# A change to a kernel

A Trainium2 kernel in raw Bass for eight cores. Each change is traced through the code before it is run; then its result is given, and at the end why.

## The inputs

From the reference program:

~~~python
D_MODEL = 1024
BATCH = 8
SEQ = 2048
DEPTH = 4
DEC_BATCH = 128
DEC_SEQ = 4
PAST_LEN = 16384
PAGE_SIZE = 128
N_MIXERS = 2
N_CONV = (DEPTH + 1) // 2
N_POOL = DEPTH // 2
CONV_W = 3
POOL_WINDOWS = (2, 4, 8, 16)
N_POOL_GROUPS = len(POOL_WINDOWS)
POOL_GROUP = D_MODEL // N_POOL_GROUPS
POOL_HIST = max(POOL_WINDOWS) - 1
D_FF = 2816
N_NORMS = 6
EPS = 1e-6
kernel_name = "macaron_conv_pool_hybrid_step"
def setup_inputs(seed: int = 0) -> dict:
    key = jax.random.key(seed)
    ks = jax.random.split(key, 14)
    f32 = jnp.float32
    nrm = lambda k, shape, sc: jax.random.normal(k, shape, f32) * sc
    return {
        "x_prompt": nrm(ks[0], (BATCH, SEQ, D_MODEL), 1.0),
        "x_sample": nrm(ks[1], (DEC_BATCH, DEC_SEQ, D_MODEL), 1.0),
        "state_conv": nrm(ks[2], (N_CONV, DEC_BATCH, CONV_W - 1, D_MODEL), 1.0),
        "state_pool": nrm(ks[3], (N_POOL, DEC_BATCH, POOL_HIST, D_MODEL), 1.0),
        "norm_gains": 1.0 + nrm(ks[4], (DEPTH, N_NORMS, D_MODEL), 0.1),
        "ffn_w_gate": nrm(ks[5], (DEPTH, 2, D_MODEL, D_FF), D_MODEL ** -0.5),
        "ffn_w_up": nrm(ks[6], (DEPTH, 2, D_MODEL, D_FF), D_MODEL ** -0.5),
        "ffn_w_down": nrm(ks[7], (DEPTH, 2, D_FF, D_MODEL), D_FF ** -0.5),
        "conv_w_in": nrm(ks[8], (N_CONV, D_MODEL, 3 * D_MODEL), D_MODEL ** -0.5),
        "conv_kernel": nrm(ks[9], (N_CONV, CONV_W, D_MODEL), CONV_W ** -0.5),
        "conv_w_out": nrm(ks[10], (N_CONV, D_MODEL, D_MODEL), D_MODEL ** -0.5),
        "pool_w_group": nrm(ks[11], (N_POOL, N_POOL_GROUPS, POOL_GROUP, POOL_GROUP), POOL_GROUP ** -0.5),
        "pool_scale": 1.0 + nrm(ks[12], (N_POOL, D_MODEL), 0.1),
    }
~~~

## The kernel

This version passes the check below. Parts that the changes do not touch are left out, as marked.

~~~python
import collections
import numpy as np
import concourse.bass as bass
import concourse.mybir as mybir
from concourse.bass_utils import run_bass_kernel_spmd
F32 = mybir.dt.float32
BF16 = mybir.dt.bfloat16
AF = mybir.ActivationFunctionType
ALU = mybir.AluOpType
D = 1024
DFF = 2816
NCH = 8
NFC = 22
SEQ = 2048
NSQ = 16
NSM = NSQ * 4
NTOK = SEQ + NSM
TS = 424
NT = 5
LAST = NT - 1
NPL = SEQ - LAST * TS
HIST = 15
SW = NSQ * 19
NGU = 8
NDN = 8
GUW = 2048
DNW = 1024
SLOTW = GUW + DNW
GMAX = 6
NBIG = 7
NRS = 3
EPS = 1e-6
N_CORES = 8
N_LAYERS = 4
N_SLOTS = 4 * 44 + 2 * 11 + 2 * 1
TW = NCH * TS
TABLE_NS = 1283.0
LOAD_NS = 11000.0
def mm_ns(w):
    return 2.4 + w / 2.4
def dve_ns(n):
    return 160.0 + n / 0.96
def act_ns(n):
    return 172.0 + n / 1.2
def pool_ns(n):
    return 154.0 + 2.27 * n
class Prog:
    def __init__(self, nc):
        self.nc = nc
        self.eng = {}
        for name in ("pe", "act", "dve", "pool", "sp"):
            self.eng[name] = dict(sem=nc.alloc_semaphore("s_" + name), count=0, waited={}, ops=[])
# ... lines 53 to 55 left out
        self.final_tokens = {}
        self.free = {n: 0.0 for n in self.eng}
        self.est_w = collections.defaultdict(float)
        self.est_r = collections.defaultdict(float)
        self.est_q = collections.defaultdict(float)
        self.table = "silu"
    def dma_sem(self, name):
        s = self.nc.alloc_semaphore(name)
        self.dma_cnt[s.num] = 0
        return s
    def ready(self, reads, writes):
        t = 0.0
        for r in reads:
            t = max(t, self.est_w[r])
        for w in writes:
            t = max(t, self.est_w[w], self.est_r[w])
        return t
    def op(self, eng, fn, reads=(), writes=(), cost=500.0, dma_sem=None, final=False, table=None, queue=None):
        e = self.eng[eng]
        deps = {}
        def add(tok):
            if tok is None:
                return
            k = tok[0].num
            if k not in deps or deps[k][1] < tok[1]:
                deps[k] = tok
        for r in reads:
            add(self.lastw.get(r))
        for w in writes:
            add(self.lastw.get(w))
            for tok in self.readers.get(w, {}).values():
                add(tok)
        waits = []
        for k, (sem, val) in deps.items():
            if eng == "pe" and sem is e["sem"]:
                continue
            if e["waited"].get(k, 0) >= val:
                continue
            e["waited"][k] = val
            waits.append((sem, val))
        if dma_sem is not None:
            self.dma_cnt[dma_sem.num] += 16
            tok = (dma_sem, self.dma_cnt[dma_sem.num])
            inc = (dma_sem, 16)
        else:
            e["count"] += 1
            tok = (e["sem"], e["count"])
            inc = (e["sem"], 1)
        e["ops"].append((waits, fn, inc))
        start = max(self.free[eng], self.ready(reads, writes))
        if table is not None and table != self.table:
            self.table = table
            start = max(self.free[eng] + TABLE_NS, start)
        if dma_sem is not None:
            self.free[eng] = start + 60.0
        else:
            self.free[eng] = start + cost
        if eng == "pool" and dma_sem is None and cost > 600.0:
            self.free["dve"] = max(self.free["dve"], start) + 0.55 * cost
        end = start + cost + 60.0
        if queue is not None:
            begin = max(start, self.est_q[queue])
            self.est_q[queue] = begin + cost
            end = begin + cost + 2500.0
        for r in reads:
            self.readers.setdefault(r, {})[tok[0].num] = tok
            self.est_r[r] = max(self.est_r[r], end)
        for w in writes:
            self.lastw[w] = tok
            self.readers[w] = {}
            self.est_w[w] = end
            self.est_r[w] = 0.0
        if final:
            self.final_tokens[tok[0].num] = tok
        return tok
    def emit(self):
        nc = self.nc
        finals = list(self.final_tokens.values())
        class FirstWait:
            def __init__(self, h):
                self._h = h
                self._pend = None
            def __getattr__(self, name):
                attr = getattr(self._h, name)
                if not callable(attr):
                    return attr
                def g(*a, **k):
                    ins = attr(*a, **k)
                    if self._pend is not None and hasattr(ins, "_wait_ge"):
                        s_, v_ = self._pend
                        self._pend = None
                        ins._wait_ge(s_, v_)
                    return ins
                return g
        def replay(name, h):
            px = FirstWait(h)
            for waits, fn, inc in self.eng[name]["ops"]:
                for s, v in waits[:-1]:
                    h.wait_ge(s, v)
                px._pend = waits[-1] if waits else None
                ins = fn(px)
                assert px._pend is None
                ins.then_inc(inc[0], inc[1])
        with nc.Block() as block:
            @block.tensor
            def _(h):
                replay("pe", h)
            @block.scalar
            def _(h):
                replay("act", h)
            @block.vector
            def _(h):
                replay("dve", h)
            @block.gpsimd
            def _(h):
                replay("pool", h)
            @block.sync
            def _(h):
                replay("sp", h)
                for s, v in finals:
                    h.wait_ge(s, v)
class Chain:
    def __init__(self):
        self.items = collections.deque()
    def op(self, eng, fn, reads=(), writes=(), **kw):
        self.items.append(("ops", [(eng, fn, list(reads), list(writes), kw)]))
    def group(self, ops):
        self.items.append(("ops", ops))
    def mark(self, m):
        self.items.append(("mark", m))
    def need(self, m):
        self.items.append(("need", m))
    def call(self, fn):
        self.items.append(("call", fn))
    def take(self, box):
        self.items.append(("take", box))
class Sched:
    SLACK = {"pe": 0.0, "act": 1200.0, "dve": 3000.0, "pool": 3000.0, "sp": 4000.0}
    AHEAD = {"pe": -300.0, "act": 1500.0, "dve": 1500.0, "pool": 1500.0, "sp": 6000.0}
    def __init__(self, P):
        self.P = P
        self.chains = []
        self.done = set()
        self.floor = 0.0
        self.free_slots = None
    def now(self):
        return max(self.P.free["pe"], self.floor)
    def step(self, ch, forced):
        P = self.P
# ... lines 205 to 223 left out
        return True
    def pump(self):
        for ch in self.chains:
            while ch.items and self.step(ch, False):
                pass
        self.chains = [c for c in self.chains if c.items]
    def force(self):
        for ch in self.chains:
            if not ch.items:
                continue
            kind, what = ch.items[0]
            if (kind == "need" and what not in self.done) or (kind == "take" and not self.free_slots):
                continue
            self.floor = max(self.floor, self.start_of(ch))
            assert self.step(ch, True)
            self.pump()
            return
        assert False, [c.items[0] for c in self.chains if c.items]
    def require(self, marker):
        self.pump()
        while marker not in self.done:
            self.force()
    def flush(self):
        self.pump()
        while self.chains:
            self.force()
def build_program():
    nc = bass.Bass("TRN2", target_bir_lowering=False)
    P = Prog(nc)
    S = Sched(P)
    x_in = nc.dram_tensor("x_in", [NT, 128, TW], F32, kind="ExternalInput").ap()
    sconv = nc.dram_tensor("sconv", [2, 128, NCH * NSQ * 2], F32, kind="ExternalInput").ap()
    spool = nc.dram_tensor("spool", [2, 128, NCH * SW], F32, kind="ExternalInput").ap()
    sold = nc.dram_tensor("sold", [2, NSQ, HIST, D], F32, kind="ExternalInput").ap()
    wstream = nc.dram_tensor("wstream", [N_SLOTS, 128, SLOTW], F32, kind="ExternalInput").ap()
    params_d = nc.dram_tensor("params", [128, 256], F32, kind="ExternalInput").ap()
    y_o = nc.dram_tensor("y_o", [NT, 128, TW], F32, kind="ExternalOutput").ap()
    cs_p = nc.dram_tensor("cs_p", [2, 128, NCH * 2], F32, kind="ExternalOutput").ap()
    cs_s = nc.dram_tensor("cs_s", [2, 128, NCH * NSQ * 2], F32, kind="ExternalOutput").ap()
    ps_p = nc.dram_tensor("ps_p", [2, 128, NCH * HIST], F32, kind="ExternalOutput").ap()
    ps_n = nc.dram_tensor("ps_n", [2, 128, NCH * NSM], F32, kind="ExternalOutput").ap()
    ps_old = nc.dram_tensor("ps_old", [2, NSQ, HIST - 4, D], F32, kind="ExternalOutput").ap()
    xd = nc.dram_tensor("xd", [NT, 128, TW], F32, kind="Internal").ap()
    hT = nc.alloc_sbuf_tensor("hT", [128, NT, NCH, TS], BF16)
    acc = nc.alloc_sbuf_tensor("acc", [128, NBIG, TW], F32)
    accb = acc.bitcast(BF16).reshape([128, NBIG, 2, NCH, TS])
    acc4 = acc.reshape([128, NBIG, NCH, TS])
    ringg = nc.alloc_sbuf_tensor("ringg", [128, NGU, GUW], BF16)
    ringd = nc.alloc_sbuf_tensor("ringd", [128, NDN, DNW], BF16)
    gt = nc.alloc_sbuf_tensor("gt", [128, 2, GMAX, TS], BF16)
    sa = nc.alloc_sbuf_tensor("sa", [128, 2, TS], F32)
    rs = nc.alloc_sbuf_tensor("rs", [128, NRS, TS], F32)
    ssum = nc.alloc_sbuf_tensor("ssum", [128, 2, TS], F32)
    params = nc.alloc_sbuf_tensor("params_sb", [128, 256], F32)
    ones_bf = nc.alloc_sbuf_tensor("ones_bf", [128, 128], BF16)
    epst = nc.alloc_sbuf_tensor("epst", [128, 2], F32)
    ZW = 2 + NPL + NSQ * 6
    zfw = nc.alloc_sbuf_tensor("zf", [128, 2 * ZW], F32)
    zf = [zfw[:, i * ZW:(i + 1) * ZW] for i in range(2)]
    tbw = nc.alloc_sbuf_tensor("tbw", [128, 1024], F32)
    tb = tbw[:, 0:2 * TS].rearrange("p (i k) -> p i k", i=2)
    pw = tbw.bitcast(BF16)
    zc = nc.alloc_sbuf_tensor("zc", [128, NCH, 2], F32)
    poolh = nc.alloc_sbuf_tensor("poolh", [128, NCH, HIST], F32)
    samp = nc.alloc_sbuf_tensor("samp", [128, NCH * NSM], F32)
    psamp = samp[:, :].rearrange("p (c k) -> p c k", c=NCH)
    csamp = samp[:, 0:NCH * NSQ * 2].rearrange("p (c k) -> p c k", c=NCH)
    chist = samp[:, NCH * NSQ * 2:2 * NCH * NSQ * 2].rearrange("p (c k) -> p c k", c=NCH)
    invc = nc.alloc_sbuf_tensor("invc", [128, 4, 16], F32)
    tmpf = nc.alloc_sbuf_tensor("tmpf", [128, 2, 16], F32)
    psa = [nc.alloc_psum_tensor(f"psa{i}", [128, 512], F32) for i in range(4)]
    pso = [nc.alloc_psum_tensor(f"pso{i}", [128, 512], F32) for i in range(3)]
    pss = nc.alloc_psum_tensor("pss", [128, 512], F32)
    gu_sem = [P.dma_sem(f"gu{i}") for i in range(NGU)]
    dn_sem = [P.dma_sem(f"dn{i}") for i in range(NDN)]
    xl_sem = [P.dma_sem(f"xl{i}") for i in range(NBIG)]
    xst_sem = [P.dma_sem(f"xst{i}") for i in range(NBIG)]
    us_sem = [P.dma_sem(f"us{i}") for i in range(2)]
    misc_sem = P.dma_sem("misc")
    yl_sem = [P.dma_sem(f"yl{i}") for i in range(4)]
    misc2_sem = P.dma_sem("misc2")
    chist_sem = P.dma_sem("chist")
    csp_sem = P.dma_sem("csp")
    css_sem = P.dma_sem("css")
    psp_sem = P.dma_sem("psp")
    psn_sem = P.dma_sem("psn")
    h2h_sem = P.dma_sem("h2h")
    pw_sem = P.dma_sem("pw")
    cnt = {"psa": 0, "pso": 0, "q": 0, "chain": 0}
    def next_psa():
        i = cnt["psa"] % 4
        cnt["psa"] += 1
        return i
    def next_pso():
        i = cnt["pso"] % 3
        cnt["pso"] += 1
        return i
    SUBS = []
    for l in range(N_LAYERS):
        SUBS.append(("ffn", l, 0))
        SUBS.append(("conv" if l % 2 == 0 else "pool", l, 0))
        SUBS.append(("ffn", l, 1))
    HALVES = [tuple(range((NT + 1) // 2)), tuple(range((NT + 1) // 2, NT))]
    LATE = [tuple(range(NT // 2)), tuple(range(NT // 2, NT))]
    sets_of = [LATE if l % 2 and s_ else HALVES for kind, l, s_ in SUBS]
    wbase = []
    base = []
    order = []
    b_ = 0
    for si, (kind, l, s_) in enumerate(SUBS):
        wbase.append(b_)
        base.append(len(order))
        n = {"ffn": NFC, "conv": 11, "pool": 1}[kind]
        if kind != "pool":
            for _ in HALVES:
# ... lines 339 to 341 left out
    class Ring:
        def __init__(self, name, buf, n, lo, hi, sems, cost):
            self.name, self.buf, self.n, self.lo, self.hi, self.sems, self.cost = name, buf, n, lo, hi, sems, cost
            self.issued = 0
            self.rel = set()
            self.ptr = 0
        def issue_one(self, after=()):
            i = self.issued
            s = i % self.n
            P.op("pool", lambda g: g.dma_start(out=self.buf[:, s, :], in_=wstream[order[i], :, self.lo:self.hi]),
                 reads=list(after), writes=[(self.name, s)], dma_sem=self.sems[s], cost=self.cost, queue="sw")
            self.issued += 1
        def can(self):
            return self.issued < min(self.ptr + self.n, len(order))
        def release(self, idxs):
            self.rel.update(idxs)
            while self.ptr in self.rel:
                self.rel.discard(self.ptr)
                self.ptr += 1
            fill()
        def key(self, idx):
            return (self.name, idx % self.n)
    GU = Ring("gu", ringg, NGU, 0, GUW, gu_sem, 3600.0)
    DN = Ring("dn", ringd, NDN, GUW, SLOTW, dn_sem, 1800.0)
    def fill(after=()):
        while True:
            if GU.can() and (GU.issued <= DN.issued or not DN.can()):
                GU.issue_one(after)
            elif DN.can():
                DN.issue_one(after)
            else:
                return
    def wcols(idx, off, n=128):
        if off < GUW:
            return ringg[:, idx % NGU, off:off + n]
        return ringd[:, idx % NDN, off - GUW:off - GUW + n]
    acc_free = collections.deque(range(NBIG))
    S.free_slots = acc_free
    acc_n = {"freed": 0}
    def acc_take():
        if not acc_free:
            S.require(("accfree", acc_n["freed"]))
        return acc_free.popleft()
    def acc_give(a):
        acc_free.append(a)
        S.done.add(("accfree", acc_n["freed"]))
        acc_n["freed"] += 1
    def akeys(a, lo=0, hi=TW):
        return [("acc", a, c) for c in range(lo // TS, (hi - 1) // TS + 1)]
    def hkeys(t, cs=range(NCH)):
        return [("h", c, t) for c in cs]
    def okeys(box, cs=range(NCH)):
        return [("of", box, c) for c in cs]
    def gcol(l, n, c):
        return (l * 6 + n) * 8 + c
    def v4(ap):
        return ap.rearrange("p (s k) -> p s k", k=4)
    def npr_of(t):
        return TS if t < LAST else NPL
    def wid(t):
        return TS if t < LAST else NPL + NSM
    P.op("sp", lambda h: h.dma_start(out=params[:], in_=params_d), writes=[("params",)], dma_sem=misc_sem, cost=3000.0)
    P.op("dve", lambda v: v.memset(ones_bf[:], 1.0), writes=[("ones",)], cost=100.0)
    P.op("dve", lambda v: v.memset(epst[:, 0:1], EPS), writes=[("eps",)], cost=100.0)
    P.op("dve", lambda v: v.memset(epst[:, 1:2], 4.0 * EPS), writes=[("eps",)], cost=100.0)
    for g in range(4):
        w = 2 << g
        P.op("dve", lambda v, g=g, w=w: v.memset(invc[:, g, :], 1.0 / w), writes=[("invc", g)], cost=100.0)
        for i in range(min(w - 1, HIST)):
            P.op("dve", lambda v, g=g, i=i: v.memset(invc[:, g, i:i + 1], 1.0 / (i + 1)), writes=[("invc", g)], cost=100.0)
    amap = {}
    def ch_square(ch, src_fn, skeys_fn, t, fine=False):
        w = wid(t)
        if fine:
            for i in range(4):
                cs = range(i * 2, i * 2 + 2)
                ch.op("act", lambda a, i=i: a.activation(out=hT[:, t, i * 2:i * 2 + 2, 0:w], in_=src_fn(i), func=AF.Square),
                      reads=skeys_fn(cs), writes=hkeys(t, cs), cost=act_ns(2 * w))
            return
        for half in range(2):
            cs = range(half * 4, half * 4 + 4)
            ch.op("act", lambda a, half=half: a.activation(out=hT[:, t, half * 4:half * 4 + 4, 0:w], in_=src_fn(half), func=AF.Square),
                  reads=skeys_fn(cs), writes=hkeys(t, cs), cost=act_ns(4 * w))
    def ch_stats(ch, t, s, half):
        w = wid(t)
        hv = [hT[:, t, 2 * i:2 * i + 2, 0:w] for i in range(4)]
        sv = ssum[:, :, 0:w]
        kw = dict(cost=dve_ns(2 * w))
        ch.group([
            ("dve", lambda v: v.tensor_tensor(out=sv, in0=hv[0], in1=hv[1], op=ALU.add), hkeys(t), [("ssum",)], kw),
            ("dve", lambda v: v.tensor_tensor(out=sv, in0=sv, in1=hv[2], op=ALU.add), hkeys(t, (4, 5)) + [("ssum",)], [("ssum",)], kw),
            ("dve", lambda v: v.tensor_tensor(out=hv[0], in0=sv, in1=hv[3], op=ALU.add), hkeys(t, (6, 7)) + [("ssum",)], hkeys(t, (0, 1)), kw),
        ])
        def f(pe):
            for c in range(2):
                mm = pe.matmul(pss[:, 0:w], lhsT=ones_bf[:], rhs=hT[:, t, c, 0:w], start=(c == 0), stop=(c == 1))
            return mm
        sc = (4.0 if half else 1.0) / D
        ei = 1 if half else 0
        ch.group([
            ("pe", f, hkeys(t, (0, 1)) + [("ones",)], [("pss",)], dict(cost=2 * mm_ns(w))),
            ("act", lambda a: a.activation(out=pss[:, 0:w], in_=pss[:, 0:w], func=AF.Ln, scale=sc, bias=epst[:, ei:ei + 1]),
             [("pss",), ("eps",)], [("pss",)], dict(cost=act_ns(w) + 65.0, table="lnexp")),
            ("act", lambda a: a.activation(out=rs[:, s, 0:w], in_=pss[:, 0:w], func=AF.Exp, scale=-0.5),
             [("pss",)], [("rs", s)], dict(cost=act_ns(w), table="lnexp")),
        ])
    def ch_post(ch, l, n, t, s, A, X, half, keep=False):
        w = wid(t)
        ch_square(ch, lambda hf: acc4[:, A["a"], hf * 4:hf * 4 + 4, 0:w], lambda cs: okeys(A, cs), t)
        ch_stats(ch, t, s, half)
        for hf in range(2):
            for c in range(hf * 4, hf * 4 + 4):
                gc_ = gcol(l, n, c)
                ch.op("dve", lambda v, c=c, gc_=gc_: v.scalar_tensor_tensor(
                    out=acc4[:, A["a"], c, 0:w], in0=acc4[:, A["a"], c, 0:w], scalar=params[:, gc_:gc_ + 1], in1=rs[:, s, 0:w],
                    op0=ALU.mult, op1=ALU.mult),
                    reads=[("of", A, c), ("rs", s), ("params",)], writes=[("of", A, c)], cost=dve_ns(w) + 40.0)
            cs = range(hf * 4, hf * 4 + 4)
            eng = "dve"
            ch.op(eng, lambda g_, hf=hf: g_.tensor_tensor(
                out=acc4[:, X["a"], hf * 4:hf * 4 + 4, 0:w], in0=acc4[:, X["a"], hf * 4:hf * 4 + 4, 0:w],
                in1=acc4[:, A["a"], hf * 4:hf * 4 + 4, 0:w], op=ALU.add),
                reads=okeys(X, cs) + okeys(A, cs), writes=okeys(X, cs), cost=dve_ns(4 * w) if eng == "dve" else pool_ns(4 * w))
        if not keep:
            ch.call(lambda: acc_give(A["a"]))
    def ch_last(ch, l, n, t, s, A, X):
        w = wid(t)
        ch_square(ch, lambda i: acc4[:, A["a"], i * 2:i * 2 + 2, 0:w], lambda cs: okeys(A, cs), t, True)
        ch_stats(ch, t, s, True)
        for i in range(4):
            cs = range(i * 2, i * 2 + 2)
            for c in cs:
                gc_ = gcol(l, n, c)
                ch.op("dve", lambda v, c=c, gc_=gc_: v.scalar_tensor_tensor(
                    out=acc4[:, A["a"], c, 0:w], in0=acc4[:, A["a"], c, 0:w], scalar=params[:, gc_:gc_ + 1], in1=rs[:, s, 0:w],
                    op0=ALU.mult, op1=ALU.mult),
                    reads=[("of", A, c), ("rs", s), ("params",)], writes=[("of", A, c)], cost=dve_ns(w) + 40.0)
            ch.op("dve", lambda v, i=i: v.tensor_tensor(
                out=acc4[:, X["a"], i * 2:i * 2 + 2, 0:w], in0=acc4[:, X["a"], i * 2:i * 2 + 2, 0:w],
                in1=acc4[:, A["a"], i * 2:i * 2 + 2, 0:w], op=ALU.add),
                reads=okeys(X, cs) + okeys(A, cs), writes=okeys(X, cs), cost=dve_ns(2 * w))
            ch.op("sp", lambda h, i=i: h.dma_start(out=y_o[t, :, i * 2 * TS:(i * 2 + 2) * TS].rearrange("p (c k) -> p c k", c=2),
                                                   in_=acc4[:, X["a"], i * 2:i * 2 + 2, :]),
                  reads=okeys(X, cs), dma_sem=yl_sem[i], final=True, cost=5000.0)
    def ch_load(ch, t, src, after=None):
        X = {}
        ch.take(X)
        if src is x_in and t == 0 and after is None:
            for i, sem in enumerate((misc2_sem, None)):
                cs = range(i * 4, i * 4 + 4)
                ch.op("sp", lambda h, i=i: h.dma_start(
                    out=acc4[:, X["a"], i * 4:i * 4 + 4, :], in_=x_in[t, :, i * 4 * TS:(i + 1) * 4 * TS].rearrange("p (c k) -> p c k", c=4)),
                    writes=okeys(X, cs), dma_sem=sem or (lambda: xl_sem[X["a"]]), cost=5000.0 + 4500.0 * i)
            return X
        if after:
            ch.op("sp", lambda h: h.dma_start(out=acc4[:, X["a"], :, :], in_=src[t].rearrange("p (c k) -> p c k", c=NCH)),
                  reads=okeys(after), writes=okeys(X), dma_sem=lambda: xl_sem[X["a"]], cost=13000.0)
            return X
        ch.op("sp", lambda h: h.dma_start(out=acc4[:, X["a"], :, :], in_=src[t].rearrange("p (c k) -> p c k", c=NCH)),
              reads=[("xd", t)] if src is xd else [], writes=okeys(X), dma_sem=lambda: xl_sem[X["a"]], cost=LOAD_NS)
        return X
    def ch_store(ch, t, X, dst):
        ch.op("sp", lambda h: h.dma_start(out=dst[t].rearrange("p (c k) -> p c k", c=NCH), in_=acc4[:, X["a"], :, :]),
              reads=okeys(X), writes=[("xd", t)], dma_sem=lambda: xst_sem[X["a"]], final=dst is y_o, cost=10000.0)
    def ch_pre(ch, l, n, t, s, X):
        w = wid(t)
        ch_square(ch, lambda hf: acc4[:, X["a"], hf * 4:hf * 4 + 4, 0:w], lambda cs: okeys(X, cs), t)
        ch_stats(ch, t, s, False)
        for c in range(NCH):
            gc_ = gcol(l, n, c)
            ch.op("dve", lambda v, c=c, gc_=gc_: v.scalar_tensor_tensor(
                out=hT[:, t, c, 0:w], in0=acc4[:, X["a"], c, 0:w], scalar=params[:, gc_:gc_ + 1], in1=rs[:, s, 0:w],
                op0=ALU.mult, op1=ALU.mult),
                reads=[("of", X, c), ("rs", s), ("params",)], writes=[("h", c, t)], cost=dve_ns(w) + 40.0)
        ch.call(lambda: acc_give(X["a"]))
    def ch_pool(ch, l, si, t, s, A, X):
        j = l // 2
        npr = npr_of(t)
        W = HIST + npr
        UW = 2 * W
        smp = t == LAST
        U = [0, UW] if not smp else [0, 0]
        a_of = lambda: A["a"]
        A0 = 2 * UW if not smp else UW
        AW = 2 * max(W, SW)
        H = [A0 + AW, A0 + AW + 2 * SW]
        acf = lambda lo, n: acc[:, a_of(), lo:lo + n]
        pair = lambda lo, w_: acf(lo, 2 * w_).rearrange("p (i k) -> p i k", k=w_)
        zfl = lambda n, w_: zfw[:, 0:n].rearrange("p (i k) -> p i k", k=w_)
        aw = lambda lo, hi: [("of", A, c) for c in range(lo // TS, (hi - 1) // TS + 1)]
        uk = lambda i: ("pu", t, i)
        ak = ("pa", t)
# ... lines 534 to 539 left out
        if smp:
            for g in range(2):
                ch.op("sp", lambda h, g=g: h.dma_start(out=acf(H[g], 2 * SW), in_=spool[j, :, g * 2 * SW:(g + 1) * 2 * SW]),
                      writes=[hk(g)] + aw(H[g], H[g] + 2 * SW), dma_sem=us_sem[g], cost=3000.0)
        def windows(src, srck, dst2, tot, w, wn):
            sh = 1
            i = 0
            while sh < w:
                dst, dk = dst2[i % 2]
                lo = 2 * sh - 1
                ch.op("pool", lambda g_, dst=dst, src=src, lo=lo, sh=sh, tot=tot: g_.tensor_tensor(
                    out=dst()[:, :, lo:tot], in0=src()[:, :, lo:tot], in1=src()[:, :, lo - sh:tot - sh], op=ALU.add),
                    reads=srck, writes=dk, cost=pool_ns(2 * tot))
                src, srck = dst, dk
                sh *= 2
                i += 1
            return src, srck
        for g in range(4):
            w = 2 << g
# ... lines 559 to 574 left out
            WA = lambda: pair(A0, W)
            WB = lambda: zfl(UW, W)
# ... lines 577 to 623 left out
        for dc in range(NCH):
            g, dsub = dc // 2, dc % 2
            box = {}
            def fp(pe, g=g, dsub=dsub, box=box):
                for cc in range(2):
                    o_ = (g * 2 + cc) * 256 + dsub * 128
                    mm = pe.matmul(pso[box["io"]][:, 0:wid(t)], lhsT=pw[:, o_:o_ + 128], rhs=hT[:, t, 2 * g + cc, 0:wid(t)],
                                   start=(cc == 0), stop=(cc == 1))
                return mm
            sc = 240 + j * 8 + dc
            ch.items.append(("pool_out", (box, fp, g, dc, sc, t, a_of, wsk_all)))
        if smp:
            ch.op("sp", lambda h: h.dma_start(out=ps_n[j], in_=samp[:, :]),
                  reads=[("samp",), ("chist",)], dma_sem=psn_sem, final=True, cost=3000.0)
            ch.op("sp", lambda h: h.dma_start(out=ps_p[j], in_=poolh[:].rearrange("p c k -> p (c k)")),
                  reads=[("poolh", g) for g in range(4)], dma_sem=psp_sem, final=True, cost=3000.0)
    def resolve(keys):
        out = []
        for k in keys:
            out.append(("acc", k[1]["a"], k[2]) if k[0] == "of" else k)
        return out
    def lazy(kw):
        d = kw.get("dma_sem")
        return dict(kw, dma_sem=d()) if callable(d) else kw
    def start_of(ch):
        kind, what = ch.items[0]
        if kind != "ops":
            return 0.0
        eng, fn, reads, writes, kw = what[0]
        return max(P.ready(resolve(reads), resolve(writes)), P.free[eng]) - S.AHEAD[eng]
    S.start_of = start_of
    step0 = S.step
    def step(ch, forced):
        kind, what = ch.items[0]
        if kind == "take":
            if not acc_free:
                return False
            what["a"] = acc_free.popleft()
            ch.items.popleft()
            return True
        if kind == "pool_out":
            box, fp, g, dc, sc, t, a_of, wsk_all = what
            io = cnt["pso"] % 3
            reads = hkeys(t, (2 * g, 2 * g + 1)) + [("pw",)]
            if not forced:
                if P.ready(reads, [("pso", io)]) > S.now() - 300.0 or P.free["act"] > S.now() + 900.0:
                    return False
            box["io"] = next_pso()
            P.op("pe", fp, reads=reads, writes=[("pso", io)], cost=2 * mm_ns(wid(t)))
            a = a_of()
            P.op("act", lambda e, io=io, dc=dc, sc=sc, a=a: e.activation(out=acc4[:, a, dc, 0:wid(t)], in_=pso[io][:, 0:wid(t)], func=AF.Copy, scale=params[:, sc:sc + 1]),
                 reads=[("pso", io), ("params",)], writes=[("acc", a, dc)] + wsk_all, cost=act_ns(wid(t)) + 30.0)
            ch.items.popleft()
            return True
        if kind == "ops":
            ch.items[0] = ("ops", [(e_, f_, resolve(r_), resolve(w_), lazy(k_)) for e_, f_, r_, w_, k_ in what])
            ok = step0(ch, forced)
            if not ok:
                ch.items[0] = ("ops", what)
            return ok
        return step0(ch, forced)
    S.step = step
    first_x = {}
    def make_chain(si, t):
        kind, l, s_ = SUBS[si] if si >= 0 else (None, 0, 0)
        ch = Chain()
        k = cnt["chain"]
        cnt["chain"] += 1
        s = k % NRS
        if k >= NRS:
            ch.need(("chain", k - NRS))
        if si < 0:
            X = ch_load(ch, t, x_in, first_x.get(t - 1))
            first_x[t] = X
            nxt = SUBS[0]
        else:
            A = {}
            ch.need(("fin", si, t))
            ch.call(lambda: A.update(a=amap.pop(t)))
            if k >= 2:
                ch.need(("x", k - 2))
            X = ch_load(ch, t, xd if si else x_in, {})
            nxt = SUBS[si + 1] if si + 1 < len(SUBS) else None
            n = 3 if kind == "conv" else (1 if s_ == 0 else 5)
            if nxt is not None and nxt[0] == "pool":
                ch_post(ch, l, n, t, s, A, X, True, keep=True)
                ch_store(ch, t, X, xd)
                ch_square(ch, lambda hf, X=X: acc4[:, X["a"], hf * 4:hf * 4 + 4, 0:wid(t)], lambda cs, X=X: okeys(X, cs), t)
                ch_stats(ch, t, s, False)
                ch_pool(ch, l, si + 1, t, s, A, X)
                ch.mark(("x", k))
                X = ch_load(ch, t, xd)
                ch_post(ch, l, 3, t, s, A, X, False)
                si += 1
                nxt = SUBS[si + 1]
            elif nxt is None and t == LAST:
                ch_last(ch, l, n, t, s, A, X)
            else:
                ch_post(ch, l, n, t, s, A, X, kind == "ffn")
            if nxt is not None or t < LAST:
                ch_store(ch, t, X, xd if nxt is not None else y_o)
        if nxt is not None:
            nk, nl, ns = nxt
            ch_pre(ch, nl, 2 if nk == "conv" else (0 if ns == 0 else 4), t, s, X)
            ch.mark(("h", si + 1, t))
        ch.mark(("x", k))
        ch.mark(("chain", k))
        S.chains.append(ch)
    outs = collections.deque()
    def run_outs(n):
        for _ in range(min(n, len(outs))):
            outs.popleft()()
            S.pump()
    def slot_ready(idx, both=False):
        while GU.issued <= idx or (both and DN.issued <= idx):
            assert outs, ("slot not loaded", idx)
            run_outs(1)
    def ffn(si):
        kind, l, s_ = SUBS[si]
        units = []
        for k, ts in enumerate(sets_of[si]):
            groups = [6, 5, 6, 5]
            if si == 0 and k == 0:
                groups = [2, 4, 5, 6, 5]
            if si == len(SUBS) - 1 and k == 1:
                groups = [6, 6, 3, 4, 3]
            assert sum(groups) == NFC and max(groups) <= GMAX
            ng = len(groups)
            gs = [sum(groups[0:i]) for i in range(ng)]
            seq = [(gi, t) for gi in range(ng) for t in ts]
            if si == len(SUBS) - 1 and k == 1:
                p, q = ng - 2, ng - 1
                seq[-6:] = [(p, ts[0]), (p, ts[1]), (q, ts[0]), (q, ts[1]), (p, ts[2]), (q, ts[2])]
            units += [(base[si] + k * NFC + gs[gi], groups[gi], gi == 0, gi == ng - 1, t, t == ts[-1]) for gi, t in seq]
        if si + 1 < len(SUBS) and SUBS[si + 1][0] == "pool":
            P.op("pool", lambda g: g.dma_start(out=pw[:], in_=wstream[wbase[si + 1], :, 0:2048]), writes=[("pw",), ("tb", 0), ("tb", 1)], dma_sem=pw_sem, cost=8000.0)
        for t in range(NT):
            make_chain(si, t)
        for ui, (b0, G, opens, ends, t, closes) in enumerate(units):
            u = ui % 2
            w = wid(t)
            if opens:
                S.require(("h", si, t))
            for jj in range(G):
                idx = b0 + jj
                slot_ready(idx)
                q = cnt["q"] % 2
                cnt["q"] += 1
                ia, ib = next_psa(), next_psa()
                def fa(pe, s, i, off, t=t, w=w):
                    for k in range(NCH):
                        mm = pe.matmul(psa[i][:, 0:w], lhsT=wcols(s, off + k * 128),
                                       rhs=hT[:, t, k, 0:w], start=(k == 0), stop=(k == NCH - 1))
                    return mm
                P.op("pe", lambda pe, fa=fa, s=idx, ia=ia: fa(pe, s, ia, 0), reads=hkeys(t) + [GU.key(idx)], writes=[("psa", ia)], cost=8 * mm_ns(w))
                P.op("pe", lambda pe, fa=fa, s=idx, ib=ib: fa(pe, s, ib, 1024), reads=hkeys(t) + [GU.key(idx)], writes=[("psa", ib)], cost=8 * mm_ns(w))
                P.op("act", lambda a, ia=ia, q=q, w=w: a.activation(out=sa[:, q, 0:w], in_=psa[ia][:, 0:w], func=AF.Silu),
                     reads=[("psa", ia)], writes=[("sa", q)], cost=act_ns(w), table="silu")
# ... lines 782 to 784 left out
                if closes:
                    GU.release([idx])
                S.pump()
                run_outs(-(-len(outs) // max(1, G - 2 - jj)))
            slots = [b0 + jj for jj in range(G)]
            for c in range(NCH):
                def out(c=c, opens=opens, ends=ends, t=t, u=u, G=G, slots=slots, closes=closes, w=w):
                    if opens and c == 0:
                        amap[t] = acc_take()
                    a = amap[t]
                    io = next_pso()
                    assert DN.issued > slots[-1]
                    def fo(pe):
                        for jj in range(G):
                            mm = pe.matmul(pso[io][:, 0:w], lhsT=wcols(slots[jj], GUW + c * 128),
                                           rhs=gt[:, u, jj, 0:w], start=(jj == 0), stop=(jj == G - 1))
                        return mm
                    P.op("pe", fo, reads=[("g", u, jj) for jj in range(G)] + [DN.key(s) for s in slots], writes=[("pso", io)], cost=G * mm_ns(w))
                    if opens:
                        P.op("act", lambda e: e.activation(out=acc4[:, a, c, 0:w], in_=pso[io][:, 0:w], func=AF.Copy),
                             reads=[("pso", io)], writes=[("acc", a, c)], cost=act_ns(w))
                    else:
                        P.op("dve", lambda v: v.tensor_tensor(out=acc4[:, a, c, 0:w], in0=pso[io][:, 0:w], in1=acc4[:, a, c, 0:w], op=ALU.add),
                             reads=[("pso", io), ("acc", a, c)], writes=[("acc", a, c)], cost=dve_ns(w))
                    if c == NCH - 1:
                        if closes:
                            DN.release(slots)
                        if ends:
                            S.done.add(("fin", si, t))
                outs.append(out)
    def conv(si):
        kind, l, s_ = SUBS[si]
        j = l // 2
        for t in range(NT):
            make_chain(si, t)
        kcol = lambda k, c: 192 + (j * 3 + k) * 8 + c
        P.op("sp", lambda h: h.dma_start(out=samp[:, NCH * NSQ * 2:2 * NCH * NSQ * 2], in_=sconv[j]), writes=[("chist",)], dma_sem=chist_sem, cost=3000.0)
        P.op("dve", lambda v: v.memset(zc[:], 0.0), writes=[("zc", c) for c in range(NCH)], cost=100.0)
        zn = 0
        for hi, ts in enumerate(HALVES):
            b0 = base[si] + hi * 11
            bslot = {}
            def b2(c, t):
                return accb[:, bslot[t], (t - ts[0]) % 2, c, 0:wid(t)]
            def b2key(c, t):
                return ("acc", bslot[t], ((t - ts[0]) % 2) * 4 + c // 2)
# ... lines 831 to 844 left out
                P.op("sp", lambda h: h.dma_start(out=cs_s[j], in_=samp[:, 0:NCH * NSQ * 2]), reads=[("samp",)], dma_sem=css_sem, final=True, cost=3000.0)
                P.op("sp", lambda h: h.dma_start(out=cs_p[j], in_=zc[:].rearrange("p c k -> p (c k)")), reads=[("zc", c) for c in range(NCH)], dma_sem=csp_sem, final=True, cost=3000.0)
            slot_ready(b0 + 10, True)
            wslots = [b0 + 8 + i for i in range(3)]
            for t in ts:
# ... lines 850 to 852 left out
                for dc in range(NCH):
                    io = next_pso()
                    def fw(pe, dc=dc, io=io, w=w, bs=[b2(cc, t) for cc in range(NCH)], wslots=wslots):
                        for cc in range(NCH):
                            mm = pe.matmul(pso[io][:, 0:w], lhsT=wcols(wslots[cc // 3], (cc % 3) * 1024 + dc * 128),
                                           rhs=bs[cc], start=(cc == 0), stop=(cc == NCH - 1))
                        return mm
# ... lines 860 to 870 left out
    def conv_step(j, c, t, s, zi, bb, bk, kcol, also):
# ... lines 872 to 875 left out
        zs = z[:, 2 + NPL:ZW].rearrange("p (s k) -> p s k", k=6)
        if not smp:
            z = zfw[:, zi * ZW:zi * ZW + 2 + TS]
        zk = ("zf", zi)
        tk = ("tb", zi)
# ... lines 881 to 886 left out
        for bank, bkey, off in ((psa[ic], ("psa", ic), 1024), (psa[iv], ("psa", iv), 2048), (pso[io], ("pso", io), 0)):
            def fm(pe, bank=bank, off=off):
                for k in range(NCH):
                    mm = pe.matmul(bank[:, 0:w], lhsT=wcols(s, off + k * 128), rhs=hT[:, t, k, 0:w],
                                   start=(k == 0), stop=(k == NCH - 1))
                return mm
            P.op("pe", fm, reads=hkeys(t) + [(DN if off == 2048 else GU).key(s)], writes=[bkey], cost=8 * mm_ns(w))
        q = cnt["q"] % 2
        cnt["q"] += 1
# ... lines 896 to 910 left out
        if smp:
            P.op("pool", lambda g_: g_.tensor_copy(out=csamp[:, c, :].rearrange("p (s k) -> p s k", k=2), in_=zs[:, :, 4:6]),
                 reads=[zk], writes=[("samp",)], cost=240.0)
        for kk, off in ((k1, 1), (k2, 2)):
            P.op("dve", lambda v, kk=kk, off=off: v.scalar_tensor_tensor(
                out=tb[:, zi, 0:npr], in0=z[:, off:off + npr], scalar=params[:, kk:kk + 1], in1=tb[:, zi, 0:npr],
                op0=ALU.mult, op1=ALU.add),
                reads=[zk, tk, ("params",)], writes=[tk], cost=dve_ns(npr))
            if smp:
                P.op("dve", lambda v, kk=kk, off=off: v.scalar_tensor_tensor(
                    out=v4(tb[:, zi, NPL:w]), in0=zs[:, :, off:off + 4], scalar=params[:, kk:kk + 1], in1=v4(tb[:, zi, NPL:w]),
                    op0=ALU.mult, op1=ALU.add),
                    reads=[zk, tk, ("params",)], writes=[tk], cost=200.0)
        P.op("dve", lambda v: v.tensor_tensor(out=bb, in0=pso[io][:, 0:w], in1=tb[:, zi, 0:w], op=ALU.mult),
             reads=[("pso", io), tk], writes=[bk], cost=dve_ns(w))
    for t in range(NT):
        make_chain(-1, t)
    S.pump()
    GU.issue_one([("acc", 0, 0)])
    fill([("acc", 0, c) for c in range(NCH)])
    for si, (kind, l, s_) in enumerate(SUBS):
        if si == 1:
            for j in range(2):
                P.op("sp", lambda h, j=j: h.dma_start(out=ps_old[j], in_=sold[j, :, 4:HIST, :]), dma_sem=h2h_sem, final=True, cost=3000.0)
        if kind == "conv":
            conv(si)
        elif kind == "ffn":
            ffn(si)
    run_outs(len(outs))
    S.flush()
    P.emit()
    return nc
def _kblock(w):
    return w.reshape(8, 128, w.shape[1]).transpose(1, 0, 2).reshape(128, 8 * w.shape[1])
def build_wstream(ffn_w_gate, ffn_w_up, ffn_w_down, conv_w_in, conv_w_out, pool_w_group):
    ws = np.zeros((N_SLOTS, 128, SLOTW), np.float32)
    i = 0
    for l in range(4):
        for s in range(2):
            if s == 1:
                j = l // 2
                if l % 2 == 0:
                    for c in range(8):
                        for part in range(3):
                            ws[i, :, part * 1024:(part + 1) * 1024] = _kblock(conv_w_in[j][:, part * 1024 + c * 128:part * 1024 + (c + 1) * 128])
                        i += 1
                    wo = conv_w_out[j].reshape(8, 128, 1024).transpose(1, 0, 2).reshape(128, 8192)
                    ws[i, :, :] = wo[:, 0:3072]
                    ws[i + 1, :, :] = wo[:, 3072:6144]
                    ws[i + 2, :, 0:2048] = wo[:, 6144:8192]
                    i += 3
                else:
                    ws[i, :, 0:2048] = pool_w_group[j].reshape(4, 2, 128, 256).transpose(2, 0, 1, 3).reshape(128, 2048)
                    i += 1
            for jf in range(NFC):
# ... lines 966 to 971 left out
def build_params(norm_gains, conv_kernel, pool_scale):
    pr = np.zeros((128, 256), np.float32)
    pr[:, 0:192] = norm_gains.reshape(24, 8, 128).transpose(2, 0, 1).reshape(128, 192)
    pr[:, 192:240] = conv_kernel.reshape(6, 8, 128).transpose(2, 0, 1).reshape(128, 48)
    pr[:, 240:256] = pool_scale.reshape(2, 8, 128).transpose(2, 0, 1).reshape(128, 16)
    return pr
_NC_CACHE = {}
def kernel(x_prompt, x_sample, state_conv, state_pool, norm_gains, ffn_w_gate, ffn_w_up, ffn_w_down,
# ... lines 980 to 992 left out
        sp = np.zeros((2, 128, NCH, NSQ, 19), np.float32)
# ... lines 994 to 1001 left out
    R = res.results
# ... lines 1003 to 1021 left out
~~~

## The check

Each version is built for the chip and then run in the instruction-level simulator with its race detector on. The run must end, and the outputs must be finite and agree with the reference within bounds. A version can fail by a data race, a semaphore race, a deadlock, NaN or inf, wrong values, a read of memory that it has not written, or a refusal by the build. The simulator fills memory that was never written with NaN and refuses most reads of bytes that still belong to an earlier tile.

## Change 1, to the kernel above

~~~diff
--- before.py
+++ after.py
@@ -27,6 +27,7 @@
 DNW = 1024
 SLOTW = GUW + DNW
 GMAX = 6
+WARM = 28
 NBIG = 7
 NRS = 3
 EPS = 1e-6
@@ -301,7 +302,7 @@
     us_sem = [P.dma_sem(f"us{i}") for i in range(2)]
     misc_sem = P.dma_sem("misc")
     yl_sem = [P.dma_sem(f"yl{i}") for i in range(4)]
-    misc2_sem = P.dma_sem("misc2")
+    xq_sem = [P.dma_sem(f"xq{i}") for i in range(4)]
     chist_sem = P.dma_sem("chist")
     csp_sem = P.dma_sem("csp")
     css_sem = P.dma_sem("css")
@@ -402,6 +403,7 @@
         return TS if t < LAST else NPL + NSM
     P.op("sp", lambda h: h.dma_start(out=params[:], in_=params_d), writes=[("params",)], dma_sem=misc_sem, cost=3000.0)
     P.op("dve", lambda v: v.memset(ones_bf[:], 1.0), writes=[("ones",)], cost=100.0)
+    P.op("dve", lambda v: v.memset(ssum[:, :, :], 0.0), writes=[("ssum",)], cost=900.0)
     P.op("dve", lambda v: v.memset(epst[:, 0:1], EPS), writes=[("eps",)], cost=100.0)
     P.op("dve", lambda v: v.memset(epst[:, 1:2], 4.0 * EPS), writes=[("eps",)], cost=100.0)
     for g in range(4):
@@ -486,16 +488,15 @@
     def ch_load(ch, t, src, after=None):
         X = {}
         ch.take(X)
-        if src is x_in and t == 0 and after is None:
-            for i, sem in enumerate((misc2_sem, None)):
-                cs = range(i * 4, i * 4 + 4)
+        if src is x_in and after is not None:
+            n = 4 if t == 0 else 1
+            m = NCH // n
+            for i in range(n):
+                cs = range(i * m, i * m + m)
                 ch.op("sp", lambda h, i=i: h.dma_start(
-                    out=acc4[:, X["a"], i * 4:i * 4 + 4, :], in_=x_in[t, :, i * 4 * TS:(i + 1) * 4 * TS].rearrange("p (c k) -> p c k", c=4)),
-                    writes=okeys(X, cs), dma_sem=sem or (lambda: xl_sem[X["a"]]), cost=5000.0 + 4500.0 * i)
-            return X
-        if after:
-            ch.op("sp", lambda h: h.dma_start(out=acc4[:, X["a"], :, :], in_=src[t].rearrange("p (c k) -> p c k", c=NCH)),
-                  reads=okeys(after), writes=okeys(X), dma_sem=lambda: xl_sem[X["a"]], cost=13000.0)
+                    out=acc4[:, X["a"], i * m:i * m + m, :], in_=x_in[t, :, i * m * TS:(i * m + m) * TS].rearrange("p (c k) -> p c k", c=m)),
+                    reads=after, writes=okeys(X, cs), dma_sem=xq_sem[i] if n > 1 else (lambda: xl_sem[X["a"]]),
+                    cost=4000.0 + 2000.0 * i if n > 1 else LOAD_NS)
             return X
         ch.op("sp", lambda h: h.dma_start(out=acc4[:, X["a"], :, :], in_=src[t].rearrange("p (c k) -> p c k", c=NCH)),
               reads=[("xd", t)] if src is xd else [], writes=okeys(X), dma_sem=lambda: xl_sem[X["a"]], cost=LOAD_NS)
@@ -503,9 +504,10 @@
     def ch_store(ch, t, X, dst):
         ch.op("sp", lambda h: h.dma_start(out=dst[t].rearrange("p (c k) -> p c k", c=NCH), in_=acc4[:, X["a"], :, :]),
               reads=okeys(X), writes=[("xd", t)], dma_sem=lambda: xst_sem[X["a"]], final=dst is y_o, cost=10000.0)
-    def ch_pre(ch, l, n, t, s, X):
+    def ch_pre(ch, l, n, t, s, X, fine=False):
         w = wid(t)
-        ch_square(ch, lambda hf: acc4[:, X["a"], hf * 4:hf * 4 + 4, 0:w], lambda cs: okeys(X, cs), t)
+        m = 2 if fine else 4
+        ch_square(ch, lambda i: acc4[:, X["a"], i * m:i * m + m, 0:w], lambda cs: okeys(X, cs), t, fine)
         ch_stats(ch, t, s, False)
         for c in range(NCH):
             gc_ = gcol(l, n, c)
@@ -683,7 +685,7 @@
             return ok
         return step0(ch, forced)
     S.step = step
-    first_x = {}
+    FIRST = [[], [("gu", 0)], [("gu", 2)], [("gu", 4)], [("gu", 6)]]
     def make_chain(si, t):
         kind, l, s_ = SUBS[si] if si >= 0 else (None, 0, 0)
         ch = Chain()
@@ -693,8 +695,7 @@
         if k >= NRS:
             ch.need(("chain", k - NRS))
         if si < 0:
-            X = ch_load(ch, t, x_in, first_x.get(t - 1))
-            first_x[t] = X
+            X = ch_load(ch, t, x_in, FIRST[t])
             nxt = SUBS[0]
         else:
             A = {}
@@ -724,7 +725,7 @@
                 ch_store(ch, t, X, xd if nxt is not None else y_o)
         if nxt is not None:
             nk, nl, ns = nxt
-            ch_pre(ch, nl, 2 if nk == "conv" else (0 if ns == 0 else 4), t, s, X)
+            ch_pre(ch, nl, 2 if nk == "conv" else (0 if ns == 0 else 4), t, s, X, si < 0 and t == 0)
             ch.mark(("h", si + 1, t))
         ch.mark(("x", k))
         ch.mark(("chain", k))
@@ -744,13 +745,15 @@
         for k, ts in enumerate(sets_of[si]):
             groups = [6, 5, 6, 5]
             if si == 0 and k == 0:
-                groups = [2, 4, 5, 6, 5]
+                groups = [2, 2, 3, 4, 6, 5]
             if si == len(SUBS) - 1 and k == 1:
                 groups = [6, 6, 3, 4, 3]
             assert sum(groups) == NFC and max(groups) <= GMAX
             ng = len(groups)
             gs = [sum(groups[0:i]) for i in range(ng)]
             seq = [(gi, t) for gi in range(ng) for t in ts]
+            if si == 0 and k == 0:
+                seq[0:6] = [(0, 0), (1, 0), (0, 1), (1, 1), (0, 2), (1, 2)]
             if si == len(SUBS) - 1 and k == 1:
                 p, q = ng - 2, ng - 1
                 seq[-6:] = [(p, ts[0]), (p, ts[1]), (q, ts[0]), (q, ts[1]), (p, ts[2]), (q, ts[2])]
@@ -763,6 +766,9 @@
             u = ui % 2
             w = wid(t)
             if opens:
+                S.pump()
+                while outs and (("h", si, t) not in S.done or P.ready(hkeys(t), []) > P.free["pe"]):
+                    run_outs(1)
                 S.require(("h", si, t))
             for jj in range(G):
                 idx = b0 + jj
@@ -923,11 +929,23 @@
                     reads=[zk, tk, ("params",)], writes=[tk], cost=200.0)
         P.op("dve", lambda v: v.tensor_tensor(out=bb, in0=pso[io][:, 0:w], in1=tb[:, zi, 0:w], op=ALU.mult),
              reads=[("pso", io), tk], writes=[bk], cost=dve_ns(w))
-    for t in range(NT):
+    warm = ssum.bitcast(BF16).reshape([128, 4 * TS])
+    def warm_up(pe):
+        for _ in range(WARM):
+            mm = pe.matmul(pss[:, 0:TS], lhsT=ones_bf[:], rhs=warm[:, 0:TS], start=True, stop=True)
+        return mm
+    P.op("pe", warm_up, reads=[("ones",), ("ssum",)], writes=[("pss",)], cost=WARM * 2 * mm_ns(TS))
+    make_chain(-1, 0)
+    S.pump()
+    GU.issue_one([("acc", 0, 2)])
+    GU.issue_one([("acc", 0, 6)])
+    GU.issue_one()
+    for i in range(3):
+        DN.issue_one()
+    fill()
+    for t in range(1, NT):
         make_chain(-1, t)
     S.pump()
-    GU.issue_one([("acc", 0, 0)])
-    fill([("acc", 0, c) for c in range(NCH)])
     for si, (kind, l, s_) in enumerate(SUBS):
         if si == 1:
             for j in range(2):
~~~

### Trace

1. The hunks in order.
 - `WARM = 28` is added.
 - `misc2_sem` becomes `xq_sem[0..3]`.
 - A DVE memset of all of `ssum` is added.
 - `ch_load` gets one branch for `x_in`, with four pieces for t=0 and one for the other tiles. `reads` now comes from a key list.
 - `ch_pre` gains `fine`.
 - `FIRST` replaces `first_x`.
 - The first FFN's first half gets groups `[2, 2, 3, 4, 6, 5]` and a permuted `seq[0:6]`.
 - An early drain of `outs` is placed before `S.require(("h", si, t))`.
 - A warm-up matmul burst reads `ssum` and writes `pss`. The start of the weight stream is reordered.

2. Semaphores and space. No SBUF or PSUM tensor is added. The semaphore count rises by three. The printed list is 5 engine semaphores, 8+8 ring, 7+7 for loads and stores, 2, 4, 4 and about eight singles, below the 256 on the core, of which some are reserved. No printed line still names `misc2_sem`.

3. The memset and warm-up operands. `ssum` is [128, 2, 424] fp32, or 848 words per partition. As bf16 that is 1696 elements, which equals `4 * TS`, so the reshape fits. `warm[:, 0:TS]` is 424 bf16 zeros, all covered by `v.memset(ssum[:, :, :], 0.0)`. `lhsT=ones_bf[:]` is [128,128] bf16, and the output is 424 fp32 of the one bank `pss`, under 512. Both operands are legal for TensorE.

4. Is the burst ordered? It reads `("ones",)` and `("ssum",)`, both DVE tokens, so one wait at the larger count covers both memsets. `FirstWait` puts it on the first matmul, and the Trainium skill's TensorE page says MATMULs start and complete in program order. The increment sits on the last of the 28. The next DVE writer of `ssum` is the first add of `ch_stats`. It finds the PE token in `readers` and waits. The next `pss` writer is PE, which skips its own semaphore, again in program order. That group begins with `start=(c == 0)`, so the zeros do not accumulate. ACT's Ln reads `pss` after the token of that later matmul. No bank conflict arises.

5. `ch_load` on the first trip: t=0, `FIRST[0]` is `[]`, which is not None, so n=4 and m=2. Piece i=0 writes chunks 0-1 from columns 0:848. Piece 3 writes chunks 6-7 from 2544:3392, and 3392 is TW. Rearranging with c=2 gives [128,2,424] on both sides. Each piece has its own semaphore, reaching 16. The fine squares read chunk pairs (0,1) to (6,7), one piece each, so each waits on the right `xq_sem[i]`.

6. Does the branch catch more than the prologue? Yes. For si=0, `make_chain` calls `ch_load(ch, t, xd if si else x_in, {})`, and `{}` is not None. Tile 0 therefore takes the four-piece path again, raising each `xq_sem` to 32, and tiles 1-4 take n=1, the old full load. `reads=after` becomes `list({})`, which is empty. The bytes are still all of x_in[t].

7. Can the second use of `xq_sem` overlap the first, so that a wait for 16 or 32 is ambiguous? Slots rotate through a FIFO of seven. The first takes are X0-X4 and A0-A2, eight in all, with 0, 1, 2 going to the first three chains and slot 0 returned first. The X of (si=0, t=0) is thus a reused slot, slot 1 in that rotation. Its DMA waits for slot 1's last DVE readers, the tile-1 `ch_pre`. Those follow on DVE the tile-0 stats, which waited for ACT squares that waited for all four `xq_sem` values of 16. The first increments and their waits lie before the second issue. The adds in `ch_post` then wait for 32 on the pieces of their half.

8. `FIRST[1..4]` names `("gu", 0)`, `("gu", 2)`, `("gu", 4)`, `("gu", 6)`. Ring keys are `(self.name, s)` with name "gu", so these match. `fill()` runs before chains 1-4 exist, so all eight slots have writers. The loads become readers of those slots, and a later refill waits for `xl_sem`. Could that be a cycle? Every wait recorded by `P.op` points at an operation recorded earlier, and each queue is replayed in recording order, so no cycle can form. A load whose slot has been refilled by then only waits longer.

9. Weight stream start. The first issue reads `("acc", 0, 2)`, written by piece 1. The second reads `("acc", 0, 6)`, written by piece 3. `make_chain(-1, 0)` and `S.pump()` precede them, with slot 0 taken. Even were a piece not yet recorded, the key serves pacing only, since the DMA touches `ringg`. Three GU and three DN issues leave both counts at 3, and `fill` reaches 8 and 8. Ring slots are initially free.

10. The group split: 2+2+3+4+6+5 = 22, maximum 6. There are 18 units for three tiles, and the permuted six are the same pairs. For each tile group 0 still precedes group 1, so `opens` copies before group 1 adds, and `outs` stays FIFO. `closes` is still t=2, after tiles 0 and 1 of that group.
 - Units 0-5 use indices 0-3, already loaded.
 - Group 2 uses 4-6.
 - Group 3 uses 7-10. GU ptr is 4 after unit (1,2), so 12 are issued. DN has also released 0-3 once those outs ran, before group 3's outs, so `DN.issued > slots[-1]` holds at 12 > 10.
 - Group 4 ends at 16, with ptr 11 giving 19. Group 5 ends at 21, with ptr 17 giving at least 22.
 
 Neither assertion fires. With G=2 the drain divisor is `max(1, ...)`, so it stays positive. `gt` reuse by `ui % 2` goes through the `g` keys; the gate product lines are left out, and the write of `gt` there is unchanged.

11. The early drain: could it exhaust `acc` slots and trip `assert False`? When tile t opens, unconsumed old A slots number at most 5-t and new ones at most t, so at most five. While no chain with a pool in it is running, `need(("x", k - 2))` keeps the X slots at two, making seven, which is `NBIG`. In the prologue at most three X slots coexist with few A slots. The loop ends because each trip removes one entry of `outs`. Running an output early only moves its recording. Its dependencies are recorded the same way. The conv body is partly left out, so its own slot use cannot be counted, but its printed hunks are unchanged.

12. `ch_pre` with `fine` only for si<0, t=0: m=2 matches the four-way square, and elsewhere m=4 matches the halves. The hT bytes written are the same.

13. Weighing. The riskiest new access is the repeated use of `xq_sem` for tile 0 of the first FFN. It is closed by the slot's DVE readers, which `writes=okeys(X, cs)` makes the DMA wait for. The warm-up read of `ssum` is closed by the new memset and its key. What remains is scheduling of slots in unseen lines. The forecast is that the version passes.

Verdict before the run: it passes the check (chance of passing: 85 in 100).

### Result

The version passed the check. It also gave the right result on a Trainium2 chip.

## Why change 1 passed

A near version failed with a semaphore race:

~~~text
SemaphoreRace: SP (I-36017) increments semaphore 144:xq2 from 16 to 32 and is not ordered after Activation (I-24935)'s wait for it >= 16, which can be met by SP (I-36013) (incremented it to 16) and also by this update: on hardware the wait may pass after either.
~~~

From that version to this one:

~~~diff
--- before.py
+++ after.py
@@ -490,9 +490,12 @@
         ch.take(X)
         if src is x_in and after is not None:
-            for i in range(4):
-                cs = range(i * 2, i * 2 + 2)
+            n = 4 if t == 0 else 1
+            m = NCH // n
+            for i in range(n):
+                cs = range(i * m, i * m + m)
                 ch.op("sp", lambda h, i=i: h.dma_start(
-                    out=acc4[:, X["a"], i * 2:i * 2 + 2, :], in_=x_in[t, :, i * 2 * TS:(i * 2 + 2) * TS].rearrange("p (c k) -> p c k", c=2)),
-                    reads=after, writes=okeys(X, cs), dma_sem=xq_sem[i], cost=4000.0 + 2000.0 * i + (4000.0 if t else 0.0))
+                    out=acc4[:, X["a"], i * m:i * m + m, :], in_=x_in[t, :, i * m * TS:(i * m + m) * TS].rearrange("p (c k) -> p c k", c=m)),
+                    reads=after, writes=okeys(X, cs), dma_sem=xq_sem[i] if n > 1 else (lambda: xl_sem[X["a"]]),
+                    cost=4000.0 + 2000.0 * i if n > 1 else LOAD_NS)
             return X
         ch.op("sp", lambda h: h.dma_start(out=acc4[:, X["a"], :, :], in_=src[t].rearrange("p (c k) -> p c k", c=NCH)),
~~~

The easiest place to break is the sharing of `xq_sem`. In the near version every prologue tile loaded in four pieces onto `xq_sem[i]`. The message has SP I-36017 raising xq2 from 16 to 32, unordered with Activation I-24935's wait for >= 16. I-36013 makes the first increment of `xq2` and I-36017 the second. With four pieces per tile these are piece 2 of tiles 0 and 1, four loads apart, on the same semaphore. Tile 1 goes to a different accumulator slot, so its keys do not make it wait for tile 0's squares. The Trainium skill's DMA page warns that two DMAs in flight on one semaphore can fill each other's count.

Here `n = 4 if t == 0 else 1` and `xq_sem[i] if n > 1 else (lambda: xl_sem[X["a"]])` send tiles 1 to 4 to the semaphore of their own slot. In the prologue only tile 0 uses `xq_sem`.

Tile 0 of the first FFN uses it again, because `{}` is not None, and takes it from 16 to 32. By then every slot has been used, so `writes=okeys(X, cs)` makes that DMA wait for a former user's DVE readers. These follow the squares that waited for 16. The deciding rule, from the message: an increment that could also meet a wait must be ordered after that wait or after the increments that the wait counted.

The trace in hindsight. The forecast was right. Step 7 decided it: it asked whether the second round on `xq_sem` could meet the waits for 16, and closed that through slot reuse. Step 6 had found that second round. Step 7's exact slot, and its claim that the tile-1 reads follow tile 0's stats on DVE, lean on scheduling in `step`, which is partly left out. Step 10 left the gate-product lines aside and step 11 could not count `conv`'s slots. The pass settles these doubts for the built schedule in the simulator, and the chip run gave the right result. The trace never said in so many words why tiles 1 to 4 must stay off `xq_sem`.

To carry over. When a load is split into pieces with one semaphore per piece, list every later DMA that raises the same semaphore and find the dependency that orders it after the earlier wait or after the increments which that wait counted. Loads into different slots have no such dependency through the slot's keys, unless the readers of a former user of the later load's slot follow that wait.
